# A change to a kernel

A Trainium2 kernel in raw Bass. Each change is traced through the code before it is run; then its result is given, and at the end why.

## The inputs

From the reference program:

~~~python
D_MODEL = 1024
BATCH = 1
SEQ = 256
DEPTH = 1
DEC_BATCH = 8
DEC_SEQ = 1
PAST_LEN = 1024
PAGE_SIZE = 128
HEAD_DIM = 64
NSA_HEADS = 8
NSA_GROUPS = 2
NSA_HPG = NSA_HEADS // NSA_GROUPS
CMP_BLK = 32
CMP_STRIDE = 16
SEL_BLK = 64
N_SEL = 16
WINDOW = 512
MOBA_HEADS = 8
MOBA_BLK = 256
MOBA_TOPK = 3
N_BUCKETS = 32
MAX_DISTANCE = 1024
PEER_HEADS = 8
PEER_N_KEYS = 128
PEER_HALF = 128
PEER_TOPK = 16
N_EXPERTS = PEER_N_KEYS * PEER_N_KEYS
NSA_QB = 64
MOBA_QB = 16
PEER_BLK = 256
DN_ALPHA = (2 * DEPTH) ** 0.25
DN_BETA = (8 * DEPTH) ** -0.25
LN_EPS = 1e-5
NEG = -1e30
SPLIT_SIZES = (NSA_HEADS * HEAD_DIM, 4 * NSA_GROUPS * HEAD_DIM, 2 * NSA_GROUPS * HEAD_DIM,
               3 * NSA_HEADS, MOBA_HEADS * HEAD_DIM, 2 * MOBA_HEADS * HEAD_DIM, 2 * D_MODEL)
N_IN = sum(SPLIT_SIZES)
kernel_name = 'hybrid_nsa_moba_peer_step'
_drawn_inputs = setup_inputs
def setup_inputs(seed: int = 0) -> dict:
    key = jax.random.key(seed)
    ks = jax.random.split(key, 24)
    f32 = jnp.float32
    n_pages = PAST_LEN // PAGE_SIZE
    n_pool = (DEC_BATCH * n_pages * 5) // 4
    win_len = min(WINDOW, PAST_LEN)
    def nrm(k, shape, scale):
        return jax.random.normal(k, shape, f32) * scale
    page_table = jax.random.permutation(ks[5], n_pool)[:DEC_BATCH * n_pages].reshape(DEC_BATCH, n_pages).astype(jnp.int32)
    return {
        'x_prompt': nrm(ks[0], (BATCH, SEQ, D_MODEL), 1.0),
        'x_sample': nrm(ks[1], (DEC_BATCH, DEC_SEQ, D_MODEL), 1.0),
        'cache_nsa': nrm(ks[2], (DEPTH, n_pool, PAGE_SIZE, 4, NSA_GROUPS, HEAD_DIM), 1.0),
        'cache_moba': nrm(ks[3], (DEPTH, n_pool, PAGE_SIZE, 2, MOBA_HEADS, HEAD_DIM), 1.0),
        'state_nsa_win': nrm(ks[4], (DEPTH, DEC_BATCH, win_len, 2, NSA_GROUPS, HEAD_DIM), 1.0),
        'page_table': page_table,
        'w_in': nrm(ks[6], (DEPTH, D_MODEL, N_IN), D_MODEL ** -0.5),
        'nsa_cmp_pe': nrm(ks[7], (DEPTH, 2, CMP_BLK, HEAD_DIM), 0.02),
        'nsa_cmp_w': nrm(ks[8], (DEPTH, 2, CMP_BLK, HEAD_DIM, HEAD_DIM), (CMP_BLK * HEAD_DIM) ** -0.5),
        'w_branch_a': nrm(ks[9], (DEPTH, NSA_HEADS * HEAD_DIM, D_MODEL), (NSA_HEADS * HEAD_DIM) ** -0.5),
        'w_branch_b': nrm(ks[10], (DEPTH, MOBA_HEADS * HEAD_DIM, D_MODEL), (MOBA_HEADS * HEAD_DIM) ** -0.5),
        'w_out': nrm(ks[11], (DEPTH, D_MODEL, D_MODEL), DN_BETA * D_MODEL ** -0.5),
        'ln1_g': 1.0 + nrm(ks[12], (DEPTH, D_MODEL), 0.02),
        'ln1_b': nrm(ks[13], (DEPTH, D_MODEL), 0.02),
        'peer_wq': nrm(ks[14], (DEPTH, D_MODEL, PEER_HEADS * 2 * PEER_HALF), D_MODEL ** -0.5),
        'peer_keys': nrm(ks[15], (DEPTH, PEER_HEADS, 2, PEER_N_KEYS, PEER_HALF), PEER_HALF ** -0.5),
        'peer_u': nrm(ks[16], (DEPTH, N_EXPERTS, D_MODEL), D_MODEL ** -0.5),
        'peer_v': nrm(ks[17], (DEPTH, N_EXPERTS, D_MODEL), DN_BETA),
        'ln2_g': 1.0 + nrm(ks[18], (DEPTH, D_MODEL), 0.02),
        'ln2_b': nrm(ks[19], (DEPTH, D_MODEL), 0.02),
        'rel_bias': nrm(ks[20], (N_BUCKETS, NSA_HEADS + MOBA_HEADS), 0.5),
    }
def setup_inputs(seed=0):
    import zlib
    import numpy as np
    out = dict(_drawn_inputs(seed))
    spreads = {}
    factors = {'nsa_cmp_pe': 3.829, 'ln2_g': 2.91, 'ln2_b': 2.842}
    for name, (base, spread) in spreads.items():
        noise = np.random.default_rng([zlib.crc32(name.encode()), seed]).standard_normal(out[name].shape)
        drawn = base * np.exp(spread * noise) if base else spread * noise
        out[name] = jnp.asarray(drawn.astype(out[name].dtype))
    for name, factor in factors.items():
        out[name] = (out[name] * factor).astype(out[name].dtype)
    return out
~~~

## The kernel

This version passes the check below. Parts that the changes do not touch are left out, as marked.

~~~python
import math
from contextlib import ExitStack
import concourse.bass as bass
from concourse import mybir
F32 = mybir.dt.float32
U32 = mybir.dt.uint32
I32 = mybir.dt.int32
ALU = mybir.AluOpType
ACT = mybir.ActivationFunctionType
AXX = mybir.AxisListType.X
P = 128
D = 1024
KD = D // P
TP = 256
NB = 8
T = TP + NB
HD = 64
NPAIR = 4
# ... lines 19 to 30 left out
T_QA, T_QB, T_KC, T_VC, T_KS, T_VS, T_KW, T_VW, T_KB, T_VB, T_GATE, T_MRG = 0, 4, 8, 9, 10, 11, 12, 13, 14, 18, 22, 23
# ... lines 32 to 35 left out
W_MRG = W_CONV + 2
W_BRANCH = W_MRG + 16
# ... lines 38 to 40 left out
RING = 8
PGRING = 3
PGW = 640
STRIP = 32
STRIPS = P // STRIP
UNROLL = 2
GROUPS = 8
HEAD_T = 2
SLOTS = 8
TURN_G = SLOTS // UNROLL
TURNS = P // 4 + 1
SAMPLE_TURN = P // 8 + 2 * HEAD_T
# ... lines 53 to 61 left out
BRANCH_BANK = (4, 6, 2, 4, 6, 2, 0, 4)
# ... lines 63 to 81 left out
def ring_slots():
    slots, before, loads, last, count = [], [], [], {}, {}
    for n in range(NW):
# ... lines 85 to 89 left out
        slot = n % RING if n < W_MRG else (n - W_MRG + 1) % PGRING if n < W_BRANCH else (n - W_BRANCH + PGRING) % RING
        if n >= W_BRANCH and n - W_BRANCH < RING and slot >= PGRING:
# ... lines 92 to 94 left out
        last[slot] = n
# ... lines 96 to 98 left out
W_SLOT, W_BEFORE, W_LOADS = ring_slots()
# ... lines 100 to 105 left out
class Chain:
    def __init__(self, eng, sem):
        self.eng, self.sem, self.base, self.off = eng, sem, 0, 0
# ... lines 109 to 112 left out
    def loose(self, ins):
        self.off += 1
        ins.then_inc(self.sem, 1)
    def settle(self):
        self.eng.wait_ge(self.sem, self.base + self.off)
    def enter(self, i, per, first=0):
        self.start, self.per = self.base + self.off, per
        self.base, self.off = i * per + (self.start - first * per), 0
# ... lines 121 to 123 left out
def hybrid_layer(nc, a):
    ctx = ExitStack()
    with ctx:
        def sb(name, shape, dt=F32):
            return ctx.enter_context(nc.sbuf_tensor(name, shape, dt))
        def sem(name):
            return ctx.enter_context(nc.semaphore(name))
        cst = sb("cst", [P, NCONST])
        x_n = sb("x_n", [P, 3, D])
        xT_r = sb("xT_r", [P, KD * T])
        feat_r = sb("feat_r", [P, NT_IN * T])
        kv_n = sb("kv_n", [P, 2, NKV, P])
        ring = sb("ring", [P, RING, D])
        big = sb("big", [P, 16384])
        pg_r = sb("pg_r", [P, NPG * PGW])
        ps = ctx.enter_context(nc.psum_tensor("ps", [P, 8, 512], F32))
# ... lines 140 to 145 left out
        feat = feat_r[:, :].rearrange("p (n t) -> p n t", t=T)
        xT = xT_r[:, :].rearrange("p (k t) -> p k t", t=T)
        ct = big[:, :].rearrange("p (a c g i n) -> p a c g i n", c=2, g=2, n=8, i=8)
        bias_p = pg_r[:, 0:4096].rearrange("p (h k) -> p h k", h=16)
        pages = ring[:, PGRING:RING, :].rearrange("p a b -> p (a b)").rearrange("p (g c) -> p g c", g=NPG)
# ... lines 151 to 158 left out
        w_out = [big[:, at:at + 4 * D].rearrange("p (n k) -> p n k", n=4) for at in (8192, 12288)]
# ... lines 160 to 162 left out
        bias_n = feat_r[:, (T_MRG + 14) * T:(T_MRG + 14) * T + 512]
# ... lines 164 to 172 left out
        mT = feat_r[:, 8 * T:16 * T].rearrange("p (k t) -> p k t", t=T)
        oT = feat_r[:, 0:KD * T].rearrange("p (k t) -> p k t", t=T)
        kc_dk = sb("kc_dk", [P, NB * NCMP_D])
        bc_keep = sb("bc_keep", [P, 240])
        x_flat = x_n[:, :, :].rearrange("p t d -> p (t d)")
# ... lines 178 to 186 left out
        lnT = sb("lnT", [P, 2, KD])
        vc_dT = big[:, 4608:4608 + NB * NCMP_D]
        kcx = feat_r[:, T_MRG * T:T_MRG * T + 576].rearrange("p (c g k) -> p c g k", c=2, g=2)
# ... lines 190 to 196 left out
        pnz = sb("pnz", [NB, 4, 4 * NB])
        scores = feat_r[:, 0:4096]
        scores_s = feat_r[:, 6144:8192]
        keysT = (feat_r[:, 16 * T:16 * T + D].rearrange("p (n k) -> p n k", n=8), pg_r[:, 4096:5120].rearrange("p (n k) -> p n k", n=8))
        h_rep = feat_r[:, 8192:9216]
        early = xT[:, :, P:2 * P]
# ... lines 203 to 208 stand in the diff
        cand = kv_flat[:, 2832:3088]
        oneh = kv_flat[:, 3088:3344]
        val = kv_flat[:, 3344:3376].rearrange("p (c k) -> p c k", c=2)
        idu = kv_flat[:, 3376:3408].bitcast(U32).rearrange("p (c k) -> p c k", c=2)
        idf = kv_flat[:, 3408:3440].rearrange("p (c k) -> p c k", c=2)
        fpos = kv_flat[:, 3440:3456].bitcast(U32)
        fi = kv_flat[:, 3456:3472].bitcast(U32)
        fif = kv_flat[:, 3472:3488]
        ea = kv_flat[:, 3488:3504]
        eb = kv_flat[:, 3504:3520]
        best = kv_flat[:, 3520:3552].rearrange("p (c k) -> p c k", c=2)
        bexp = kv_flat[:, 3552:3584].rearrange("p (c k) -> p c k", c=2)
# ... lines 221 to 242 left out
        w_used = sem("w_used")
        bias_in, biasd_in = sem("bias_in"), sem("biasd_in")
        proj_sb, gates_sb = sem("proj_sb"), sem("gates_sb")
# ... lines 246 to 265 left out
        m_sb, mix_sb, ln_in, h_sb, hT_mm, hT_sb = (
            sem(n) for n in ("m_sb", "mix_sb", "ln_in", "h_sb", "hT_mm", "hT_sb"))
        keys_in, q_sb, sc_mm, sc_sb = (sem(n) for n in ("keys_in", "q_sb", "sc_mm", "sc_sb"))
        fsub_sb, gexp_sb, e_sb, hs_out, gs_out, es_out, hrep_in, gks_in, eis_in = (
            sem(n) for n in ("fsub_sb", "gexp_sb", "e_sb", "hs_out", "gs_out", "es_out", "hrep_in", "gks_in", "eis_in"))
        idx_st, idx_go = sem("idx_st"), sem("idx_go")
        uv_in = [sem(f"uv_in{i}") for i in range(SLOTS)]
        dot_sb, v_used, gel_sb = sem("dot_sb"), sem("v_used"), sem("gel_sb")
        ss_out, ss_in = sem("ss_out"), sem("ss_in")
        diag_sb, nm_sb, y_sb, dve_go = sem("diag_sb"), sem("nm_sb"), sem("y_sb"), sem("dve_go")
# ... lines 276 to 281 stand in the diff
        MRG_BANK = [(3, 6, 3, 4, 3)[i] if i < 5 else i % 2 for i in range(16)]
        EXP_AFTER = (0, 0, 1, 1)
        MRG_BEHIND = [(6,), (7,), (8, 9), (10,), (11,), (12, 13), (14,), (15,)]
        win_mm = sem("win_mm")
        brt_mm, m0_sb, out0_mm = (sem(n) for n in ("brt_mm", "m0_sb", "out0_mm"))
        q0_mm, q0_sb, sc0_mm, sc0_sb = (sem(n) for n in ("q0_mm", "q0_sb", "sc0_mm", "sc0_sb"))
        wo_in, lnT_in = [sem("wo_in0"), sem("wo_in1")], sem("lnT_in")
        out_w, out_kv, out_y = sem("out_w"), sem("out_kv"), sem("out_y")
# ... lines 290 to 319 left out
        def _(sp):
            def weight(n):
                if W_BEFORE[n] is not None:
                    sp.wait_ge(w_used, W_BEFORE[n] + 1)
                sp.dma_start(ring[:, W_SLOT[n], :], a["wall"][n]).then_inc(w_in[W_SLOT[n]], 16)
            sp.dma_start(ring[:, 0, 0:D // 2], a["wall"][0][:, 0:D // 2]).then_inc(w0_in, 16)
            sp.dma_start(ring[:, 0, D // 2:], a["wall"][0][:, D // 2:]).then_inc(w_in[0], 16)
# ... lines 327 to 331 left out
            with sp.Fori(1, turns) as it:
                for j in range(RING):
                    sp.wait_ge(w_used, it * RING + (j + 1 - RING))
                    sp.dma_start(ring[:, j:j + 1, :], a["wall"][bass.ds(it * RING + j, 1), :, :].rearrange("a p c -> p a c")
# ... lines 336 to 339 left out
            sp.wait_ge(w_used, W_CONV)
            for half in range(2):
                if half == 0:
                    load_chunk(sp, range(4), 0, 0, 0, None, kv_in)
                    sp.dma_start(a["win_sample"][:, 0:511, :], a["win_state"][:, 1:512, :]).then_inc(out_w, 16)
                    sp.wait_ge(w_used, W_MRG)
# ... lines 346 to 356 left out
            for b in range(2, NB):
                load_values(sp, (0, 2), b)
                for i in MRG_BEHIND[b - 2]:
                    if W_MRG + i + PGRING < W_BRANCH:
# ... lines 361 to 364 left out
            for n in range(W_BRANCH, W_OUT):
# ... lines 366 to 370 left out
            sp.wait_ge(out_kv, 16 * 9)
            sp.dma_start(x_n[:, 0:2, :], a["x_prompt"].rearrange("(t p) d -> p t d", p=P)).then_inc(x_in, 16)
            sp.dma_start(x_n[0:NB, 2, :], a["x_sample"]).then_inc(x_in, 16)
# ... lines 374 to 383 left out
            sp.dma_start(h_scr, x_n[0:NB, 2, :]).then_inc(hs_out, 16)
# ... lines 385 to 399 left out
            for n, (out, rows) in enumerate(((a["y_prompt"][0:P, :], x_n[:, 0, :]), (a["y_sample"], x_n[0:NB, 2, :]), (a["y_prompt"][P:TP, :], x_n[:, 1, :]))):
# ... lines 401 to 405 left out
            sp.wait_ge(out_kv, 16 * 9)
        @block.gpsimd
        def _(pool):
# ... lines 409 to 412 left out
            with pool.Fori(0, NB * NPG - 2 * (T_MRG // 2)) as g:
                load_segment(pool, g, ct_in)
            pool.dma_start(bias_p, a["bias_p"].rearrange("p (h k) -> p h k", h=16)).then_inc(bias_in, 16)
            pool.wait_ge(w_used, W_MRG)
# ... lines 417 to 419 left out
            pool.wait_ge(proj_sb, T_MRG + 2)
# ... lines 421 to 423 left out
            for r in range(2):
                rows = slice(r * HD, (r + 1) * HD)
                for j in range(NPAIR):
                    st = j * STRIP + r
                    own(pool.tensor_scalar(qm[rows, st:st + (P + 2) * 7 + 1:P + 2], feat[rows, T_QB + j, TP:T], SCALE, None, ALU.mult))
                    st = j + 4 * r
                    own(pool.tensor_scalar(qa_r[rows, st:st + 72 * 7 + 1:72], feat[rows, T_QA + j, TP:T], SCALE, None, ALU.mult))
            own.settle()
            pool.engine_nop().then_inc(qbd_sb, 1)
            for half in range(2):
                with pool.Fori(1 - half, NB // 2) as i:
                    for r in range(2):
                        load_chunk(pool, range(2, 4), i * 2 + r, 4 * half, r, i + NB // 2 * half, kvp_in)
# ... lines 437 to 442 stand in the diff
                pool.wait_ge(idx_st, turn + 1)
                pool.sem_inc(idx_go, 1)
                for g in range(TURN_G):
                    if not zero:
                        pool.wait_ge(v_used, turn * SLOTS + (UNROLL * (g + 1) - SLOTS))
                        pool.sem_inc(idx_go, 1)
                    for s in range(UNROLL):
                        slot = g * UNROLL + s
                        if zero and slot in (4, 6):
                            pool.wait_ge(w_used, W_OUT + 4 * (slot // 2 - 1))
# ... lines 453 to 468 left out
        def _(act):
            for k in range(0, KD, 2):
                act.dma_start(xT[:, k:k + 2, :], a["xT"].rearrange("p (k t) -> p k t", t=T)[:, k:k + 2, :]).then_inc(xk_in[k // 2], 16)
            act.sem_inc(proj_sb, 2)
            act.wait_ge(pt_in, 16)
            with act.Fori(0, T_MRG // 2) as i:
                for j in range(2):
                    load_segment(act, i * 2 + (NB * NPG - 2 * (T_MRG // 2) + j), cta_in)
                    act.wait_ge(w_used, i * 2 + (j + 1))
                    nc.scalar.copy(feat[:, bass.ds(i * 2 + j, 1), :], ps[:, j:j + 1, 0:T]).then_inc(proj_sb, 1)
            act.wait_ge(w_used, T_MRG)
            nc.scalar.copy(feat[:, T_GATE, :], ps[:, 0, 0:T]).then_inc(proj_sb, 1)
            act.wait_ge(proj_sb, T_MRG + 2)
            for c in range(2):
                for g in range(2):
                    for r in range(2):
                        nc.scalar.copy(kcx[r * HD:(r + 1) * HD, c, g, 0:TP // 2],
                                       feat[g * HD:(g + 1) * HD, T_KC + c, r:TP:2]).then_inc(kcx_sb, 1)
            for g in range(1, 12, 2):
                if g == 3:
                    nc.scalar.activation(feat[:, T_GATE, :], feat[:, T_GATE, :], ACT.Sigmoid).then_inc(gates_sb, 1)
# ... lines 490 to 494 left out
                nc.scalar.copy(dst, src if g < 8 else src[0:NB]).then_inc(kvt_a, 1)
            act.wait_ge(kvt_a, 6)
            act.wait_ge(kvt_v, 6)
            for tt in range(2):
                r = slice(tt * P, (tt + 1) * P)
                for nm, lo, hi in (("nsa_prompt", 0, 4), ("win_prompt", 4, 6), ("moba_prompt", 6, 14)):
                    act.dma_start(a[nm][r, :].rearrange("p (n c) -> p n c", c=P), kv_n[:, tt, lo:hi, :]).then_inc(out_kv, 16)
            act.dma_start(a["nsa_sample"].rearrange("p (n c) -> p n c", c=P), smp_n[:, 0:4, :]).then_inc(out_kv, 16)
            act.dma_start(a["moba_sample"].rearrange("p (n c) -> p n c", c=P), smp_n[:, 6:14, :]).then_inc(out_kv, 16)
            act.dma_start(a["win_sample"][:, 511, :].rearrange("p (n c) -> p n c", c=P), smp_n[:, 4:6, :]).then_inc(out_kv, 16)
            own = Chain(act, act_own)
            for c in range(2):
                act.wait_ge(w_used, W_CONV + c + 1)
                for g in range(2):
                    src, dst = slice((1 - g) * HD, (2 - g) * HD), slice(g * HD, (g + 1) * HD)
                    lo = 1 - g
                    nc.scalar.copy(other_p[dst, c, :], ps[src, 1 + c, 18 * g + lo:18 * g + lo + 17]).then_inc(csh_sb, 1)
                    nc.scalar.copy(other[dst, c, :, :], ps[src, 4 + 2 * c + g, :].rearrange("p (b n) -> p b n", b=NB)[:, :, lo:lo + NCMP_D]
                                   ).then_inc(csh_sb, 1)
            def merge_copy(i):
                n = W_MRG + i
                act.wait_ge(w_used, n + 1)
                if i < MRG_AHEAD:
                    nc.scalar.copy(feat[:, T_MRG + i, :], ps[:, MRG_BANK[i], 0:T]).then_inc(proj_sb, 1)
                else:
                    nc.scalar.activation(feat[:, T_MRG + i, :], ps[:, MRG_BANK[i], 0:T], ACT.Sigmoid).then_inc(proj_sb, 1)
# ... lines 521 to 532 left out
            def turn(u, s):
# ... lines 534 to 536 left out
                nc.scalar.copy(pT[0:rows, 0:n], ps[0:rows, 2, 0:n]).then_inc(pt_a, 1)
# ... lines 538 to 548 left out
            done = MRG_EARLY
            for i, v in enumerate((pc, pm, psl, pw)):
                for _ in range(EXP_AFTER[i]):
                    merge_copy(done)
                    done += 1
# ... lines 554 to 557 left out
                if i == 0:
                    act.wait_ge(kev_sb, 2)
                    rows_of = psl[:, 0:1024].rearrange("p (s g k) -> p s g k", s=2, g=STRIPS)
                    for g in range(STRIPS):
                        for b in range(2):
                            nc.scalar.copy(rows_of[b * STRIP:(b + 1) * STRIP, :, g, :], by_page[g * STRIP:(g + 1) * STRIP, :, b, :]).then_inc(psl_sb, 1)
            for i in range(done, MRG_AHEAD):
                merge_copy(i)
            act.wait_ge(proj_sb, T_MRG + 2 + MRG_AHEAD)
            nc.scalar.activation(feat[:, T_MRG:T_MRG + MRG_AHEAD, :], feat[:, T_MRG:T_MRG + MRG_AHEAD, :], ACT.Sigmoid).then_inc(mgate_sb, 1)
# ... lines 568 to 573 left out
            def features(tt):
                act.wait_ge(hT_mm, tt + 1)
                r = P if tt < 2 else NB
                for k in range(KD if tt else KD // 2):
                    nc.scalar.activation(xT[:, k, tt * P:tt * P + r], ps[:, (0, 6, 0)[tt] + k // 4, (k % 4) * P:(k % 4) * P + r], ACT.Identity,
                                         bias=lnT[:, 1, k:k + 1], scale=lnT[:, 0, k:k + 1]).then_inc(hT_sb, 1)
            act.wait_ge(var_sb, 1)
            nc.scalar.sqrt(dev1[:, 0, 0:1], dev1[:, 1, 0:1]).then_inc(std_sb, 1)
            act.wait_ge(lnT_in, 16)
            features(0)
            def first_features(n):
                act.wait_ge(q0_mm, n + 1)
                if n >= 2:
                    act.wait_ge(sc0_mm, n - 1)
                nc.scalar.copy(qT2[:, n % 2, 0:P], ps[:, n % 2, 0:P]).then_inc(q0_sb, 1)
            def first_scores(n):
                act.wait_ge(sc0_mm, n + 1)
                at = rest[:, n, :] if n < 2 else early[:, n, :] if n < 8 else scores[:, n * P:(n + 1) * P]
                nc.scalar.copy(at, ps[:, 2 + n % 2, 0:P]).then_inc(sc0_sb, 1)
            def other_features(n):
                act.wait_ge(w_used, W_Q + n + 1)
                if n >= 2:
                    act.wait_ge(sc_mm, n - 1)
                nc.scalar.copy(qT2[:, n % 2, P:T], ps[:, n % 2, P:T]).then_inc(q_sb, 1)
            def other_scores(n):
                act.wait_ge(sc_mm, n + 1)
                nc.scalar.copy(scores[:, 2048 + n * P:2048 + (n + 1) * P], ps[:, 2 + n % 2, P:2 * P]).then_inc(sc_sb, 1)
                nc.scalar.copy(scores_s[0:NB, n * P:(n + 1) * P], ps[0:NB, 2 + n % 2, 2 * P:3 * P]).then_inc(sc_sb, 1)
# ... lines 602 to 606 left out
            def weights(g, q, weight_of, sample=False):
# ... lines 608 to 614 left out
                own.settle()
# ... lines 616 to 625 left out
                    act.wait_ge(nm_sb, found(tt, h))
                weights(h * GROUPS + (TURN_G * turn0(tt, h) + q), kept(tt, h, q),
                        lambda s: gk[:, tt, bass.ds(h * TOPK + (q * UNROLL + s), 1)])
            def heads(tt, lo, hi):
                with act.Fori(lo, hi) as h:
                    own.enter(h, GROUPS * UNROLL, lo)
# ... lines 632 to 654 stand in the diff
                    mix_features(6)
                    mix_features(7)
                if g - 1 in FIRST_AT:
                    first_features(FIRST_AT[g - 1])
                if g - 1 in OTHERS_AT:
                    other_features(OTHERS_AT[g - 1])
                if g - 2 in FIRST_AT:
                    first_scores(FIRST_AT[g - 2])
# ... lines 663 to 690 left out
        def _(pe):
            mm, tp = nc.tensor.matmul, nc.tensor.transpose
            def proj_body(it, tiles):
                for j in range(tiles):
# ... lines 695 to 699 left out
                    pe.wait_ge(proj_sb, it * RING + (j + 1))
                    for k in range(KD):
                        if initial and k % 2 == 0:
                            pe.wait_ge(xk_in[k // 2], 16)
                        if initial and k == KD // 2:
                            pe.wait_ge(w_in[0], 16)
                        last = mm(ps[:, j % 2, 0:T], ring[:, j, k * P:(k + 1) * P], xT[:, k, :], start=(k == 0), stop=(k == KD - 1))
                    last.then_inc(w_used, 1)
            full = T_MRG // RING
# ... lines 709 to 711 left out
            proj_body(full, T_MRG - full * RING)
            pe.wait_ge(proj_sb, T_MRG + 2)
            pe.wait_ge(cst_in, 16)
            def rows_of_keys(g):
# ... lines 716 to 718 left out
                for i in range(n):
                    t = KV0 + (g % 4) * 4 + i
                    if g < 8:
                        last = tp(ps[:, 2 + g % 2, i * P:(i + 1) * P], feat[:, t, (g // 4) * P:(g // 4 + 1) * P], ident)
                    else:
                        last = tp(ps[0:NB, 2 + g % 2, i * P:(i + 1) * P], feat[:, t, TP:T], ident)
# ... lines 725 to 727 left out
            pe.wait_ge(ct_in, 16 * (NB * NPG - 2 * (T_MRG // 2)))
            pe.wait_ge(cta_in, 16 * 2 * (T_MRG // 2))
            pe.wait_ge(pe_in, 16)
            for c in range(2):
                n = W_CONV + c
                pe.wait_ge(w_in[W_SLOT[n]], 16 * W_LOADS[n])
                if c:
                    pe.wait_ge(kvt_v, 6)
                for i in range(8):
                    w = ring[:, W_SLOT[n], i * P:(i + 1) * P]
                    for g in range(2):
                        mm(ps[:, 4 + 2 * c + g, :].rearrange("p (a n) -> p a n", n=8), w, ct[:, :, c, g, i, :], start=(i == 0), stop=(i == 7))
                    if c == 0 and i == 0:
                        pe.wait_ge(kcx_sb, 8)
                    last = mm(ps[:, 1 + c, 0:36].rearrange("p (g n) -> p g n", g=2), w,
# ... lines 743 to 746 left out
                    if c == 0 and i == 5:
                        pe.wait_ge(gates_sb, 1)
                        for tt in range(2):
                            gate = tp(ps[:, 0, tt * P:(tt + 1) * P], feat[:, T_GATE, tt * P:(tt + 1) * P], ident)
                        gate.then_inc(kvt_mm, 1)
                last.then_inc(w_used, 1)
            def merge_gate(i):
                n = W_MRG + i
                pe.wait_ge(w_in[W_SLOT[n]], 16 * W_LOADS[n])
                if i >= 2:
                    pe.wait_ge(proj_sb, T_MRG + 2 + (i - 1))
                for k in range(KD):
                    last = mm(ps[:, MRG_BANK[i], 0:T], ring[:, W_SLOT[n], k * P:(k + 1) * P], xT[:, k, :],
                              start=(k == 0), stop=(k == KD - 1))
                last.then_inc(w_used, 1)
# ... lines 762 to 770 left out
            def keys(s, j):
                if s == 0:
                    return kc_p[:, 0, 0:NCMP_P]
                return feat[:, {1: T_KS, 2: T_KW, 3: T_KB + j}[s], 0:TP]
            def scores(u, j, s):
# ... lines 776 to 778 left out
                q = feat[:, (T_QB if s == 3 else T_QA) + j, 0:TP]
# ... lines 780 to 818 left out
            def decode_scores(c):
# ... lines 820 to 832 left out
                at = b // 4 * STRIP
# ... lines 834 to 840 left out
            pe.wait_ge(proj_sb, T_MRG + 2 + 1)
# ... lines 842 to 857 left out
            for b, at in halves:
                mm(ps[at:at + STRIP, 4, 0:NCMP_D], qbd_a[:, b, at:at + STRIP], kc_dk[:, b * NCMP_D:(b + 1) * NCMP_D], start=b % 4 == 0, stop=b % 4 == 3,
                   tile_position=(0, at))
            pe.wait_ge(ez_sb, 1)
            mm(ps[:, 4, 64:65], ez[:, 2 * ROWS:], cst[:, C_ONE:C_ONE + 1], start=True, stop=True)
            for i in (1, 2):
                mm(ps[0:ROWS, 4, 64 + i:65 + i], ez[:, (i - 1) * ROWS:i * ROWS], cst[:, C_ONE:C_ONE + 1], start=True, stop=True)
            mm(ps[0:ROWS, 4, 72:75], gz[:, :], cst[0:24, C_B24:C_B24 + 3], start=True, stop=True).then_inc(sd_mm, 1)
            pe.wait_ge(winpg_in, 16)
            for b, at in halves:
                last = mm(ps[at:at + STRIP, 5, :], qbd_a[:, b, at:at + STRIP], win_k[:, b, :], start=b % 4 == 0, stop=b % 4 == 3, tile_position=(0, at))
# ... lines 869 to 871 left out
            mm(ps[0:ROWS, 2, 0:NCMP_D], cst[0:ROWS, C_GSUM:C_GSUM + ROWS], pc, start=True, stop=True).then_inc(imp_mm, 1)
# ... lines 873 to 886 left out
            mm(ps[0:NB, 6, 320:328], cst[:, C_SELM:C_SELM + 8], small[:, 64:72], start=True, stop=True)
            mm(ps[0:NB, 6, 328:344], cst[0:ROWS, C_SELB:C_SELB + 8], small[0:ROWS, 72:88], start=True, stop=True).then_inc(pnew_mm, 1)
            tp(ps[0:NCMP_D, 6, 256:320], pc, cst[0:ROWS, 0:ROWS]).then_inc(pdt_mm, 1)
            merge_gate(5)
            pe.wait_ge(proj_sb, T_MRG + 2 + 5)
            pe.wait_ge(pdt_sb, 1)
            pe.wait_ge(pnz_sb, 1)
            def add_own(b):
                pe.wait_ge(od_sb, b + 1)
                mm(ps[0:4 * NB, 2, 0:P], cst[:, C_ZJ + 28 - 4 * b:C_ZJ + 60 - 4 * b], sel_n[:, b % 2, :], start=b == 0, stop=b == NB - 1)
                mm(ps[0:NB, 3, :], cst[:, C_ZE + 7 - b:C_ZE + 15 - b], sel_m[:, b % 2, :], start=b == 0, stop=b == NB - 1).then_inc(oc_mm, 1)
                if b == 0:
                    for at, t in ((0, T_VS), (2, T_VW)):
                        for g in range(2):
                            mm(ps[0:4 * NB, 2, g * HD:(g + 1) * HD], pnz[:, at + g, :], smp_n[:, t - KV0, g * HD:(g + 1) * HD], start=False, stop=False)
                    mm(ps[0:NB, 3, :], ident[0:NB, 0:NB], new_m, start=False, stop=False)
            for b in range(NB):
# ... lines 904 to 911 left out
                for first in range(0, NPG, STRIPS):
                    for k in range(STRIPS):
                        g = first + k
                        if g % 2 == 0:
                            pe.wait_ge(vp_in[b % 2][g // 2], 32 * (b // 2 + 1))
                        mm(ps[strip[k], moba, :], pTm[:, g, rb], held[:, g, 0:512], start=first == 0, stop=first > 0, tile_position=(0, k * STRIP))
                    for k in range(STRIPS):
                        g = first + k
                        x = mm(ps[strip[k], nsa, 0:P], pTs[:, g, rb], held[:, g, 512:640], start=first == 0, stop=False, tile_position=(0, k * STRIP))
# ... lines 921 to 924 left out
                for k in range(STRIPS):
                    mm(ps[strip[k], nsa, 0:P], pTw[:, k, rb], win_v[:, b, k, :], start=False, stop=k > 0, tile_position=(0, k * STRIP))
                on = ps[strip[0], nsa, 0:P]
                mm(on, pTc[:, rb], vc_dn[:, b, :], start=False, stop=True).then_inc(od_mm, 1)
# ... lines 929 to 934 left out
            pe.wait_ge(proj_sb, T_MRG + 2 + 16)
            def branch(n, cols, bank, done):
                w = W_BRANCH + n
                for m in range(2):
                    for k in range(4):
                        last = mm(ps[:, bank + m, cols], ring[:, W_SLOT[w], (m * 4 + k) * P:(m * 4 + k + 1) * P], oT[:, m * 4 + k, cols],
                                  start=(k == 0), stop=(k == 3))
                last.then_inc(done, 1)
            first, others = slice(0, P), slice(P, T)
            for n in range(8):
                w = W_BRANCH + n
                pe.wait_ge(w_in[W_SLOT[w]], 16 * W_LOADS[w])
                if n >= 2:
                    pe.wait_ge(m0_sb, n - 1)
                branch(n, first, 4 + 2 * (n % 2), brt_mm)
# ... lines 950 to 955 left out
            for c in range(2):
                pe.wait_ge(wo_in[c], 16)
                for k in range(KD):
                    last = mm(ps[:, c, :], mT[:, k, first], w_out[c][:, :, k * P:(k + 1) * P], start=(k == 0), stop=(k == KD - 1))
                last.then_inc(out0_mm, 1)
            def rows_to_features(tt):
                r = P if tt < 2 else NB
                pe.wait_ge(nrm_sb, tt + 1)
                for half in range(2):
                    for i in range(4):
                        k = half * 4 + i
                        last = tp(ps[:, (0, 6, 0)[tt] + half, i * P:i * P + r], x_n[0:r, tt, k * P:(k + 1) * P], ident[0:r, 0:r])
                last.then_inc(hT_mm, 1)
            def features_times(n, cols, done):
                w = W_Q + n
                for k in range(KD):
                    last = mm(ps[:, n % 2, cols], ring[:, W_SLOT[w], k * P:(k + 1) * P], xT[:, k, cols], start=(k == 0), stop=(k == KD - 1))
                last.then_inc(done, 1)
            def keys_of(n):
                return keysT[n // 8][:, n % 8, :]
            def first_query(n):
                w = W_Q + n
                pe.wait_ge(w_in[W_SLOT[w]], 16 * W_LOADS[w])
                if n >= 2:
                    pe.wait_ge(q0_sb, n - 1)
                features_times(n, first, q0_mm)
            def first_keys(n):
                pe.wait_ge(q0_sb, n + 1)
                if n >= 2:
                    pe.wait_ge(sc0_sb, n - 1)
# ... lines 986 to 993 stand in the diff
            rows_to_features(0)
            other_branch(2)
            pe.wait_ge(hT_sb, KD)
            first_query(0)
            first_query(1)
            pe.wait_ge(keys_in, 32)
            pe.wait_ge(m_sb, 3)
            first_keys(0)
            first_keys(1)
            other_branch(3)
# ... lines 1004 to 1018 stand in the diff
                    pe.wait_ge(mix_sb, n - 1)
                for tt in (1, 2):
                    r = P if tt < 2 else NB
                    last = tp(ps[0:r, 2 + n % 2, tt * P:(tt + 1) * P], mixT[:, n % 2, (tt - 1) * P:(tt - 1) * P + r], ident)
                last.then_inc(mixt_mm, 1)
            for n in range(8):
                if n >= 2:
                    pe.wait_ge(mixt_sb, n - 1)
                for k in range(KD):
                    last = mm(ps[:, n % 2, others], w_out[n // 4][:, n % 4, k * P:(k + 1) * P], mT[:, k, others], start=(k == 0), stop=(k == KD - 1))
# ... lines 1029 to 1034 stand in the diff
                if n == 0:
                    pe.wait_ge(hT_sb, 3 * KD)
                if n >= 2:
                    pe.wait_ge(q_sb, n - 1)
                features_times(n, others, w_used)
            def other_keys(n):
                pe.wait_ge(q_sb, n + 1)
                if n >= 2:
                    pe.wait_ge(sc_sb, 2 * (n - 1))
                for tt in (1, 2):
                    r = P if tt < 2 else NB
                    last = mm(ps[0:r, 2 + n % 2, tt * P:(tt + 1) * P], qT2[:, n % 2, tt * P:tt * P + r], keys_of(n), start=True, stop=True)
                last.then_inc(sc_mm, 1)
            def residual(tt):
                for c in range(2):
                    if tt < 2:
                        mm(ps[:, 4 + 2 * tt + c, :], alpha_id, x_n[:, tt, c * 512:(c + 1) * 512], start=True, stop=False)
                    else:
                        mm(ps[0:NB, c, :], alpha_id[0:NB, 0:NB], x_n[0:NB, 2, c * 512:(c + 1) * 512], start=True, stop=False)
            def add_row(tt, at, slot, c, stop):
                row = uv_rows[:, slot, D + c * 512:D + (c + 1) * 512]
                if tt < 2:
                    return mm(ps[:, 4 + 2 * tt + c, :], at, row, start=False, stop=stop)
                return mm(ps[0:NB, c, :], at, row, start=False, stop=stop)
# ... lines 1059 to 1074 left out
            def add_last_rows():
                pe.wait_ge(diag_sb, SLOTS * TURNS)
                at = kept(1, 7, GROUPS - 1)
                for s in range(UNROLL):
                    last = add_row(1, diag[:, at, s, :], SLOTS - UNROLL + s, 0, s == UNROLL - 1)
                last.then_inc(sum0_mm, 1)
                for s in range(UNROLL):
                    add_row(1, diag[:, at, s, :], SLOTS - UNROLL + s, 1, s == UNROLL - 1).then_inc(v_used, 1)
            pe.wait_ge(h_sb, 1)
            residual(0)
            for g in range(ITEM_HEADS * GROUPS):
# ... lines 1086 to 1094 left out
                if g - 1 in FIRST_AT:
                    pe.wait_ge(sc_sb, 2 * sum(at < g - 1 for at in OTHERS_AT))
                    first_keys(FIRST_AT[g - 1])
                if g - 1 in OTHERS_AT:
                    pe.wait_ge(sc0_sb, 4 + sum(at < g - 1 for at in FIRST_AT))
                    other_keys(OTHERS_AT[g - 1])
                if g in FIRST_AT:
                    pe.wait_ge(q_sb, sum(at < g for at in OTHERS_AT))
                    first_query(FIRST_AT[g])
                if g in OTHERS_AT:
                    pe.wait_ge(q0_sb, 4 + sum(at < g for at in FIRST_AT))
# ... lines 1106 to 1108 left out
            pe.wait_ge(q0_sb, 16)
# ... lines 1110 to 1127 left out
        def _(dve):
# ... lines 1129 to 1145 left out
            for r in range(2):
# ... lines 1147 to 1149 left out
                q = lambda t: feat[rows, t:t + 4, TP:T]
                own.loose(STT(ez[rows, 2 * ROWS:].rearrange("p (j b r) -> p j b r", j=NPAIR, r=2)[:, :, 0:NB, r], q(T_QB), SCALE,
                              feat[rows, T_KB:T_KB + 4, TP:T], ALU.mult, ALU.mult))
                for i, t in ((1, T_KS), (2, T_KW)):
                    own.loose(STT(put(i)[:, 4 * r:4 * r + 4, :], q(T_QA), SCALE,
                        feat[rows, t:t + 1, TP:T].broadcast_to([HD, 4, NB]), ALU.mult, ALU.mult))
            own.loose(TT(gz[:, :].rearrange("p (b h) -> p b h", h=8), feat[0:24, T_GATE, TP:T].unsqueeze(2).broadcast_to([24, NB, 8]),
                   cst[0:24, C_M24:C_M24 + 8].unsqueeze(1).broadcast_to([24, NB, 8]), ALU.mult))
            own.settle()
            v.engine_nop().then_inc(ez_sb, 1)
            for c in range(2):
# ... lines 1161 to 1165 left out
                for g in range(2):
                    dst = (kc_dk[:, :], vc_dT)[c].rearrange("p (b n) -> p b n", b=NB)
                    STT(dst[half[g]], ps[half[g], 4 + 2 * c + g, :].rearrange("p (b n) -> p b n", b=NB)[:, :, g:g + NCMP_D],
                        kc_p[half[g], c, 16:17], other[half[g], c, :, :], ALU.add, ALU.add).then_inc(comp_sb, 1)
# ... lines 1170 to 1211 left out
            def weigh(u, j, s):
# ... lines 1213 to 1232 left out
                else:
                    own(TT(o_part[:, :].rearrange("p (t r d) -> p t r d", t=2, r=2), src, wb, ALU.mult))
                    TT(out, out, o_part[:, :].rearrange("p (t r d) -> p t r d", t=2, r=2), ALU.add).then_inc(o_sb, 1)
# ... lines 1236 to 1324 left out
            dve.wait_ge(proj_sb, T_MRG + 2 + 4)
            v.memset(ps[:, 4:6, :], 0.0).then_inc(strips_zero, 1)
            dve.wait_ge(pmt_mm, 1)
            for half in range(2):
                to = pTm[:, 4 * half:4 * half + 4, :].rearrange("p g (b j r) -> p g b j r", b=NB, j=NPAIR)
# ... lines 1330 to 1360 left out
            dve.wait_ge(mgate_sb, 1)
            dve.wait_ge(proj_sb, T_MRG + 2 + 16)
            dve.wait_ge(out_kv, 16 * 9)
            first, others = slice(0, P), slice(P, T)
            def gate_sum(n, cols, bank, done):
# ... lines 1366 to 1369 left out
                dve.sem_inc(done, 1)
# ... lines 1371 to 1378 left out
            def gate_sum_others(lo, hi):
                for n in range(lo, hi):
                    dve.wait_ge(w_used, W_BRANCH + n + 1)
                    gate_sum(n, others, BRANCH_BANK[n], m_sb)
# ... lines 1383 to 1391 left out
            TS(dev1[:, 1, 0:1], mean_var[:, 0, 1:2], EPS, None, ALU.add).then_inc(var_sb, 1)
# ... lines 1393 to 1395 left out
            TS(x_n[:, 0, :], x_n[:, 0, :], mean_var[:, 0, 0:1], dev1[:, 1, 0:1], ALU.subtract, ALU.mult).then_inc(nrm_sb, 1)
# ... lines 1397 to 1399 left out
            for k in range(KD // 2, KD):
                TS(xT[:, k, 0:P], ps[:, 1, (k % 4) * P:(k % 4 + 1) * P], lnT[:, 0, k:k + 1], lnT[:, 1, k:k + 1], ALU.mult, ALU.add).then_inc(hT_sb, 1)
            gate_sum_others(2, 3)
            def mix_others(lo, hi):
                for n in range(lo, hi):
                    dve.wait_ge(mixt_mm, n + 1)
                    cols = slice(n * P, (n + 1) * P)
                    own.loose(STT(x_n[:, 1, cols], x_n[:, 1, cols], ALPHA, ps[:, 2 + n % 2, P:2 * P], ALU.mult, ALU.add))
                    own.loose(STT(x_n[0:NB, 2, cols], x_n[0:NB, 2, cols], ALPHA, ps[0:NB, 2 + n % 2, 2 * P:3 * P], ALU.mult, ALU.add))
                    own.settle()
                    dve.sem_inc(mix_sb, 1)
# ... lines 1411 to 1415 left out
            def other_variances():
# ... lines 1417 to 1420 left out
                TS(dev1[:, 1, 1:3], mean_var[:, 1:3, 1], EPS, None, ALU.add).then_inc(var_sb, 1)
            def norm_rows(tt):
# ... lines 1423 to 1426 left out
                TS(x_n[0:r, tt, :], x_n[0:r, tt, :], mean_var[0:r, tt, 0:1], dev1[0:r, 1, tt:tt + 1], ALU.subtract, ALU.mult).then_inc(nrm_sb, 1)
            def layer_rows(tt):
                r = P if tt < 2 else NB
                own(TT(x_n[0:r, tt, :], x_n[0:r, tt, :], ln_rows[0:r, 0, :], ALU.mult))
                own(TT(x_n[0:r, tt, :], x_n[0:r, tt, :], ln_rows[0:r, 1, :], ALU.add))
                dve.sem_inc(h_sb, 1)
            norms = [2]
            def layer_norm(tt, src, summed):
                r = P if tt < 2 else NB
                xr = x_n[0:r, tt, :]
# ... lines 1437 to 1439 left out
                own.settle()
                own(v.bn_aggr(stats[0:r, 12:14], stats[0:r, 0:12].rearrange("p (a b) -> p a b", a=2)))
                TS(stats[0:r, 14:15], stats[0:r, 13:14], EPS, None, ALU.add).then_inc(var_sb, 1)
# ... lines 1443 to 1446 left out
                for c in range(2):
                    half = slice(c * 512, (c + 1) * 512)
                    STT(xr[:, half], xr[:, half], stats[0:r, 14:15], ln_rows[0:r, 3, half], ALU.mult, ALU.add).then_inc(y_sb, 1)
            def find(tt, h, part):
# ... lines 1451 to 1454 left out
                def largest(k):
# ... lines 1456 to 1458 left out
                    own.settle()
# ... lines 1460 to 1462 left out
                    own.settle()
                if part == 0:
# ... lines 1465 to 1474 left out
                    own.settle()
                elif part == 1:
                    largest(8)
                    own.loose(v.tensor_copy(idf[0:r], idu[0:r]))
                    own(TT(cand[0:r].rearrange("p (i j) -> p i j", i=16), val[0:r, 0, :].unsqueeze(2).broadcast_to([r, 16, 16]),
                           val[0:r, 1:2, :].broadcast_to([r, 16, 16]), ALU.add))
# ... lines 1481 to 1493 left out
                else:
                    io = cst[0:r, C_IDX:C_IDX + 16].unsqueeze(1).broadcast_to([r, 16, 16])
                    oh = oneh[0:r].rearrange("p (k i) -> p k i", k=16)
                    for half, dst in ((0, ea), (1, eb)):
# ... lines 1498 to 1504 left out
                        own(v.tensor_reduce(dst[0:r], oh, AXX, ALU.add))
                    own(STT(ea[0:r], ea[0:r], 128.0, eb[0:r], ALU.mult, ALU.add))
# ... lines 1507 to 1514 left out
            def dot(g, q, turn, hrow):
                if not (isinstance(g, int) and g < GROUPS):
                    dve.wait_ge(gel_sb, g + (1 - GROUPS))
                for s in range(UNROLL):
                    slot = (q % TURN_G) * UNROLL + s
                    dve.wait_ge(uv_in[slot], turn * 16 + 16)
                    v.tensor_tensor_reduce(out=uv_rows[:, slot, 0:D], in0=uv_rows[:, slot, 0:D], in1=hrow, scale=1.0, scalar=0.0,
                                           op0=ALU.mult, op1=ALU.add, accum_out=dots[:, q, s:s + 1]).then_inc(dot_sb, 1)
            def head(tt, h, before, after, scored={}):
                for q in range(GROUPS):
                    if q in scored:
                        dve.wait_ge(sc0_sb, scored[q])
# ... lines 1527 to 1541 left out
                    for job in before.get(q, ()):
                        find(*job)
                    dot(h * GROUPS + (TURN_G * turn0(tt, h) + q), kept(tt, h, q), h * HEAD_T + (turn0(tt, h) + q // TURN_G), x_n[:, tt, :])
# ... lines 1545 to 1548 left out
                     {6: [(tt, h + 1, h + (NH + 3) if tt else h + 2)]}, {} if tt else {6: h * 2 + 6})
            def heads(tt, lo, hi, per):
                with dve.Fori(lo, hi) as h:
                    own.enter(h, per, lo)
                    steady(tt, h)
                own.leave(hi - lo)
# ... lines 1555 to 1577 stand in the diff
            dot(5, 5, 1, x_n[:, 0, :])
            normalise(0, 1, 2)
            dve.wait_ge(sc0_sb, 6)
            find(0, 2, 0)
            dot(6, 6, 1, x_n[:, 0, :])
            find(0, 2, 1)
            dot(7, 7, 1, x_n[:, 0, :])
            steady(0, 1)
            head(0, 2, {0: [(0, 3, 2)], 1: [(0, 3, 3)], 7: [(0, 4, 0), (0, 4, 1)]}, {6: [(0, 3, 4)]}, {7: 10})
            at = own.base + own.off
            steady(0, 3)
            per = own.base + own.off - at
# ... lines 1590 to 1595 left out
            at = own.base + own.off
            steady(1, 0)
            per = own.base + own.off - at
            def tile_out(tt):
                src = ps[0:NB, 0:2, :] if tt == 2 else ps[:, 4 + 2 * tt:6 + 2 * tt, :]
                done = (v_used, SLOTS * (P // 8, TURNS, SAMPLE_TURN + 1)[tt])
                layer_norm(tt, src.rearrange("p a b -> p (a b)"), ((sum0_mm, 1) if tt == 1 else done, done))
# ... lines 1603 to 1605 left out
            for q in range(TURN_G):
                dot(TURN_G * SAMPLE_TURN + q, q, SAMPLE_TURN, h_rep)
# ... lines 1608 to 1623 left out
def shape_constants(np):
# ... lines 1625 to 1631 left out
    c[:, C_MASKC:C_MASKC + 2] = (dist_c[:, 0] >= 0).T
# ... lines 1633 to 1650 left out
def kernel(**inputs):
# ... lines 1652 to 1657 left out
    cols = lambda lo, n: w[:, lo:lo + n]
    wq_a = cols(0, 512).reshape(D, 8, 64)[:, pair].reshape(D, 512)
    gate = cols(1280, 24).reshape(D, 8, 3)[:, pair].reshape(D, 24)
    gate = np.concatenate([gate, np.zeros((D, P - 24), np.float32)], axis=1)
    w_feat = np.concatenate([wq_a, cols(1304, 512), cols(512, 512), cols(1024, 256), cols(1816, 1024), gate, cols(2840, 2048)], axis=1)
# ... lines 1663 to 1669 left out
    wall = np.concatenate([tiles(w_feat)[:T_MRG], conv.reshape(2, P, D), tiles(w_feat)[T_MRG:], tiles(branch), tiles(i["w_out"][0]), tiles(i["peer_wq"][0])], axis=0)
# ... lines 1671 to 1692 left out
    bias_d = np.stack([np.concatenate([tab_dec[back, 0:ROWS].T, np.zeros((P - ROWS, PAST + 1), np.float32)]), tab_dec[back, ROWS:].T], axis=1)
# ... lines 1694 to 1696 left out
    arrays = {
        "bias_p": bias_p, "bias_n": bias_n, "bias_d": bias_d.reshape(P, 2 * (PAST + 1)), "consts": consts,
        "xT": x_all.T.reshape(KD, P, T).transpose(1, 0, 2).reshape(P, KD * T),
# ... lines 1700 to 1723 left out
~~~

## The check

Each version is built for the chip and then run in the instruction-level simulator with its race detector on. The run must end, and the outputs must be finite and agree with the reference within bounds. A version can fail by a data race, a semaphore race, a deadlock, NaN or inf, wrong values, a read of memory that it has not written, or a refusal by the build. The simulator fills memory that was never written with NaN and refuses most reads of bytes that still belong to an earlier tile.

## Change 1, to the kernel above

~~~diff
--- before.py
+++ after.py
@@ -203,6 +203,7 @@
         kv_flat = kv_n[:, :, :, :].rearrange("p t n c -> p (t n c)")
         diag = kv_flat[:, 0:2048].rearrange("p (g s k) -> p g s k", g=GROUPS, s=UNROLL)
         mtmp = kv_flat[:, 1256:1256 + T]
+        part_of = kv_flat[:, 0:5 * 2 * (T - P)].rearrange("p (n m t) -> p n m t", n=5, m=2)
         mixT = kc_dk[:, 0:2 * (T - P)].rearrange("p (r t) -> p r t", r=2)
         qT2 = kv_flat[:, 2048:2048 + 2 * T].rearrange("p (r t) -> p r t", r=2)
         rest = kv_flat[:, 2576:2832].rearrange("p (c k) -> p c k", c=2)
@@ -276,6 +277,7 @@
         sum0_mm = sem("sum0_mm")
         nrm_sb, csh_sb = sem("nrm_sb"), sem("csh_sb")
         var_sb, std_sb = sem("var_sb"), sem("std_sb")
+        ocp_sb, mp_sb = sem("ocp_sb"), sem("mp_sb")
         mgate_sb, mixt_mm, mixt_sb, kev_sb = (sem(n) for n in ("mgate_sb", "mixt_mm", "mixt_sb", "kev_sb"))
         MRG_EARLY = 2
         MRG_AHEAD = 6
@@ -437,6 +439,15 @@
             pool.dma_start(win_v, a["win_vr"].rearrange("b p c -> p b c")).then_inc(winv_in, 16)
             for b in range(NB):
                 load_values(pool, (1, 3), b)
+            pool.wait_ge(mgate_sb, 1)
+            pool.wait_ge(proj_sb, T_MRG + 2 + 16)
+            for n in range(3, 8):
+                to = mT[:, n, P:T]
+                pool.wait_ge(ocp_sb, 2 * (n - 2))
+                own.loose(pool.tensor_tensor(to, part_of[:, n - 3, 0, :], feat[:, T_MRG + n, P:T], ALU.mult))
+                own.loose(pool.tensor_tensor(part_of[:, n - 3, 1, :], part_of[:, n - 3, 1, :], feat[:, T_MRG + 8 + n, P:T], ALU.mult))
+                own.settle()
+                pool.tensor_tensor(to, to, part_of[:, n - 3, 1, :], ALU.add).then_inc(mp_sb, 1)
             def fetch_turn(turn, half, idx_ap):
                 zero = isinstance(turn, int) and turn == 0
                 pool.tensor_copy(idx_r[:, half, :], idx_ap).then_inc(idx_st, 1)
@@ -632,23 +643,31 @@
                     for q in range(GROUPS):
                         head_group(tt, h, q)
                 own.leave(hi - lo)
+            def other_parts(n):
+                act.wait_ge(w_used, W_BRANCH + n + 1)
+                for m in range(2):
+                    nc.scalar.copy(part_of[:, n - 3, m, :], ps[:, BRANCH_BANK[n] + m, P:T]).then_inc(ocp_sb, 1)
             first_features(0)
             first_features(1)
             first_scores(0)
             first_scores(1)
-            first_features(2)
-            first_features(3)
+            act.wait_ge(out_kv, 16 * 9)
+            for n in range(3, 8):
+                other_parts(n)
             expert_exps(1, 0)
-            first_scores(2)
-            first_scores(3)
             def mix_features(n):
                 act.wait_ge(w_used, W_OUT + n + 1)
                 if n >= 2:
                     act.wait_ge(mixt_mm, n - 1)
                 nc.scalar.copy(mixT[:, n % 2, :], ps[:, n % 2, P:T]).then_inc(mixt_sb, 1)
-            act.wait_ge(out_kv, 16 * 9)
-            for n in range(6):
+            for n in range(4):
                 mix_features(n)
+            first_features(2)
+            first_features(3)
+            mix_features(4)
+            mix_features(5)
+            first_scores(2)
+            first_scores(3)
             for g in range(ITEM_HEADS * GROUPS):
                 head_group(0, *divmod(g, GROUPS))
                 if g == 0:
@@ -986,8 +1005,10 @@
                 mm(ps[:, 2 + n % 2, first], qT2[:, n % 2, first], keys_of(n), start=True, stop=True).then_inc(sc0_mm, 1)
             pe.wait_ge(oTd_sb, 1)
             def other_branch(n):
-                if n in (3, 4, 7):
-                    pe.wait_ge(m_sb, n - 2 if n < 7 else 4)
+                if n in (3, 4):
+                    pe.wait_ge(m_sb, n - 2)
+                if n == 7:
+                    pe.wait_ge(ocp_sb, 2)
                 branch(n, others, BRANCH_BANK[n], w_used)
             other_branch(0)
             other_branch(1)
@@ -1004,15 +1025,10 @@
             other_branch(4)
             pe.wait_ge(sc0_sb, 2)
             other_branch(5)
-            first_query(2)
-            first_query(3)
-            pe.wait_ge(q0_sb, 4)
+            pe.wait_ge(q0_sb, 2)
             other_branch(6)
             other_branch(7)
-            pe.wait_ge(m_sb, 6)
-            first_keys(2)
-            first_keys(3)
-            pe.wait_ge(m_sb, 8)
+            pe.wait_ge(mp_sb, 5)
             def mix_rows(n):
                 pe.wait_ge(mixt_sb, n + 1)
                 if n >= 2:
@@ -1029,6 +1045,12 @@
                 last.then_inc(w_used, 1)
                 if n:
                     mix_rows(n - 1)
+                if n == 3:
+                    first_query(2)
+                    first_query(3)
+                if n == 5:
+                    first_keys(2)
+                    first_keys(3)
             def other_query(n):
                 w = W_Q + n
                 pe.wait_ge(w_in[W_SLOT[w]], 16 * W_LOADS[w])
@@ -1555,23 +1577,22 @@
             dve.wait_ge(sc0_sb, 2)
             for part in range(4):
                 find(0, 0, part)
-            gate_sum_others(3, 8)
             own(TS(alpha_id, ident, ALPHA, None, ALU.mult))
             dve.wait_ge(ln_in, 64)
             dve.wait_ge(hT_mm, 1)
             layer_rows(0)
             normalise(0, 0, 1)
-            dve.wait_ge(sc0_sb, 4)
-            find(0, 1, 0)
             mix_others(0, 2)
             dot(0, 0, 0, x_n[:, 0, :])
             mix_others(2, 4)
+            dot(1, 1, 0, x_n[:, 0, :])
+            dve.wait_ge(sc0_sb, 4)
+            find(0, 1, 0)
+            mix_others(4, 6)
             find(0, 1, 1)
-            dot(1, 1, 0, x_n[:, 0, :])
-            mix_others(4, 6)
-            find(0, 1, 2)
             dot(2, 2, 0, x_n[:, 0, :])
             mix_others(6, 8)
+            find(0, 1, 2)
             dot(3, 3, 0, x_n[:, 0, :])
             find(0, 1, 3)
             dot(4, 4, 1, x_n[:, 0, :])
~~~

### Trace

1. Hunks in order.
   - Buffers: `part_of` is a new view of `kv_flat` columns 0 to 1360 (5·2·136).
   - Semaphores: `ocp_sb` and `mp_sb` are new.
   - Pool: waits for the gates, then for n=3..7 does two multiplies and an add into `mT[:, n, P:T]`.
   - ACT: `other_parts(3..7)` copies branch banks to `part_of`. The `out_kv` wait moves up. The order becomes mix 0..3, features 2,3, mix 4,5, scores 2,3.
   - PE `other_branch`: branch 7 waits `ocp_sb` 2 instead of `m_sb` 4.
   - PE middle: `first_query(2)`, `first_query(3)`, `first_keys(2)`, `first_keys(3)` leave. The waits `q0_sb` 4, `m_sb` 6 and `m_sb` 8 go with them. `q0_sb` 2 and `mp_sb` 5 come in.
   - PE output loop: queries 2,3 follow n=3 and keys 2,3 follow n=5, in banks 0,1 and 2,3.
   - DVE: `gate_sum_others(3, 8)` goes, and `find(0, 1, *)` moves behind the early mixes.

2. `part_of` against its neighbours. The last piece, n=7 m=1, sits at columns 1224 to 1360; `mtmp` starts at 1256. Can DVE still be using `mtmp`? PE passes `pe.wait_ge(m_sb, 3)` before `other_branch(3)`, and ACT copies n=7 only after `w_used` reaches `W_BRANCH + 8`. The remaining gate sums are n=0..2, so `m_sb` 3 closes it. The old `kv_n` rows are being stored by six of the nine DMAs (6 + 3), and ACT now waits `out_kv, 16 * 9` ahead of the copies. `diag` also covers these columns, but ACT writes it in the head groups, behind `mix_features`. Those wait on matmuls that PE issues after `mp_sb` 5, so Pool's reads have ended.

3. Pool counts. For n=3 the wait is `2 * (n - 2)` = 2, for n=5 it is 6, for n=7 it is 10. ACT increments twice per n in order, so each value covers that n's two copies. Both products are `own.loose`, and `own.settle()` stands before the add, which also answers the Trainium skill's GPSIMD warning that consecutive Pool instructions do not order the cores against each other. All operands are SBUF, so Pool's lack of PSUM access does not matter. `mp_sb` ends at 5, and PE waits 5. `mT` rows 0..2 come from DVE under `m_sb` 3.

4. Branch banks. n=3 uses 4,5; n=4 uses 6,7; n=5 uses 2,3; n=6 uses 0,1; n=7 uses 4,5. Branch 7 waits `ocp_sb` 2, both reads of n=3. Branch 6 waits `q0_sb` 2, so features 0 and 1 have been read out of banks 0 and 1. Branch 5 keeps `sc0_sb` 2. `mp_sb` 5 implies all ten copies, so the output loop finds banks 0 to 3 read. No conflict so far.

5. Deadlock question. DVE's early mixes need PE `mix_rows`, which need ACT mixes 0..3; these need only PE n=0..3. PE n=4 waits `mixt_sb` 3 and n=5 waits 4, both met by ACT's first four. `mix_rows(4)` waits `mix_sb` 3, given in `mix_others(2, 4)` behind `dot(0, ...)`, which uses slots 0 and 1; Pool's printed extra waits are on slots 4 and 6 only. `sc0_sb` 4 needs `first_keys(3)` after PE n=5, and DVE waits for it only after `mix_others(2, 4)`. No cycle appears in the printed lines. Other waits on `m_sb` above 3 may stand in left-out lines; none is printed.

6. Queries inside the output loop. Output n writes `ps[:, n % 2, others]`, and ACT `mix_features(n)` reads the same columns. After n=3, `mix_rows(2)` waits `mixt_sb` 3, so mixes 0..2 are read. Then `first_query(2)` writes bank 0, columns 0:128; mix 2 was bank 0's last reader, so this is ordered.
   `first_query(3)` writes bank 1, columns 0:128. Which wait says that `mix_features(3)`, reading bank 1 columns 128:264, has ended? That would be `mixt_sb` 4. The query waits only `w_in` and `q0_sb` 2, which features 0 and 1 already met. The ACT read and the PE write of one bank, all quadrants, are unordered.

7. The return direction. After the queries ACT reads bank 0 in `first_features(2)` and bank 1 in `first_features(3)`. PE n=4 writes bank 0 after `mixt_sb` 3, met before; nothing waits `q0_sb` 3. PE n=5 writes bank 1 after `mixt_sb` 4, which ACT gives before either feature copy. Both pairs are unordered. The columns are disjoint, so no value is overwritten. The removed `pe.wait_ge(q0_sb, 4)` had ordered these copies ahead of later writes to banks 0 and 1.

8. Keys inside the loop. After n=5, `mix_rows(4)` waits `mix_sb` 3, so DVE has read mixes 0..2. `first_keys(2)` writes bank 2 columns 0:128, last read by mix 2, or filled by `mix_rows(4)` just before. DVE reads mix 4 only after `sc0_sb` 4, so bank 2 is ordered on the DVE side.
   `first_keys(3)` writes bank 3. DVE `mix_others` for n=3 reads `ps[:, 3, P:2 * P]` and would be covered by `mix_sb` 4, but the keys wait only `q0_sb` 4 and `sc0_sb` 2. DVE begins that read directly after the increment that releases PE, so an overlap in time is plausible here.
   `mix_rows(5)`, after n=6, writes bank 3 after `mixt_sb` 6 and `mix_sb` 4. ACT's `first_scores(3)` follows mix 5, so it may still be reading bank 3 then.

9. Does disjointness of columns excuse these? The Trainium skill's PSUM page says that a collision is by bank and 32-partition quadrant, that disjoint columns of a bank still collide, and that semaphores should guard by bank. The printed code elsewhere orders by bank: `pe.wait_ge(q_sb, sum(at < g for at in OTHERS_AT))` stands before `first_query(FIRST_AT[g])`, whose columns differ from the other features'. The new places have no such wait.

10. Operand and first-read check. The ACT copies are PSUM to SBUF in fp32. The Pool gates are covered by `mgate_sb` and `proj_sb` T_MRG + 18. Each piece of `part_of` is written whole before Pool reads it. Nothing points to NaN or wrong values.

11. Weighing. The data path is counted correctly and no cycle shows. The faults are missing same-bank orders, among them `first_query(3)` against `mix_features(3)`, outputs 4 and 5 against `first_features(2)` and `first_features(3)`, `first_keys(3)` against `mix_others` n=3, and `mix_rows(5)` against `first_scores(3)`. The first is met earliest. The forecast is a PSUM bank conflict reported as a data race. The doubt is whether the detector judges by bank when bytes are disjoint; if it does not, the version should pass.

Verdict before the run: it fails with a data race (chance of passing: 36 in 100).

### Result

The version failed with a data race.

~~~text
PsumBankConflict: PSUM bank conflict (core 0): Activation READ(ps) and the earlier PE WRITE(ps) both use PSUM bank 1, partitions 0-31, and nothing orders them: the earlier instruction is PE instruction #1252 and engine Activation is only synchronized with PE instructions through #1241.
Prior Instruction I-5749 :  PE Matmult wait:S[q0_sb]>=2 out=[dt.float32@ps_set+512:[[4096, 128], [1, 128]]] in=[dt.float32@xT_r_set:[[2112, 128], [1, 128]], dt.float32@ring_set+6144:[[8192, 128], [1, 128]]] start_tensor_calc=True stop_tensor_calc=False tile_size=(128, 128) tile_position=(0, 0) 
Current Instruction I-2766 : ACT TensorCopy wait:S[mixt_mm]>=2 out=[dt.float32@kc_dk_set+136:[[504, 128], [1, 136]]] in=[dt.float32@ps_set+640:[[4096, 128], [1, 136]]]  update:S[mixt_sb]++1
~~~

## Trying a fix

Step 6: PE #1252, `first_query(3)`, writes bank 1 at `ps_set+512` under `q0_sb` 2; Activation, synchronized through #1241, reads `ps_set+640` in `mix_features(3)`. It needs `mixt_sb` 4. Steps 7 and 8 need `q0_sb` 4, `mix_sb` 4 and `sc0_sb` 4.

~~~diff
--- before.py
+++ after.py
@@ -1048,8 +1048,12 @@
                 if n == 3:
                     first_query(2)
+                    pe.wait_ge(mixt_sb, 4)
                     first_query(3)
+                    pe.wait_ge(q0_sb, 4)
                 if n == 5:
                     first_keys(2)
+                    pe.wait_ge(mix_sb, 4)
                     first_keys(3)
+                    pe.wait_ge(sc0_sb, 4)
             def other_query(n):
                 w = W_Q + n
~~~

The four waits order every printed read and write of banks 0 to 3 around the moved queries and keys. Each count is reachable: ACT gives `mixt_sb` 4, then `q0_sb` 4, before mix 4; DVE gives `mix_sb` 4 before it waits for `sc0_sb` 4; ACT gives the latter after mix 5. The remaining risk is a second fault in left-out lines, such as a wait on `m_sb` above 3 or an order that the removed waits had carried. Chance of passing: 80 in 100.

The patched version passed the check.

The pass confirms that the four waits leave no conflict that the check sees and no deadlock. The patched version was not run on a chip. The patch cures the fault and keeps the move. It waits somewhat early: output 4 needs only `q0_sb` 3, and `sc0_sb` 4 is first needed by `mix_rows(5)`, so output 6 is ordered behind the score copies without need. No wait was tested alone.

## Why change 1 failed

The rule comes from the Trainium skill's PSUM page: two engines must not touch one PSUM bank and quadrant unordered, even in disjoint columns.

Before the change both queries preceded the output loop, with `pe.wait_ge(q0_sb, 4)` behind them and the ACT copies in the same order.

A chip is exposed too: overlapping accesses raise `PSUM_COLLISION` and corrupt reads. Whether they overlap in time was not run.

The trace in hindsight. The forecast before the first run was right. Step 6 decided it.

The result settles the doubt in step 11: the checker judges by bank although columns 0 to 128 and 128 to 264 are disjoint.

Steps 7 and 8 named further pairs: outputs 4 and 5 against `first_features(2)` and `first_features(3)`, `first_keys(3)` against the n=3 mix, and `mix_rows(5)` against `first_scores(3)`. None was reported, since the run stopped first. The patched version orders them all, so its pass does not show which of them the checker would have reported. Step 5 rested partly on left-out lines for `m_sb`, and said so; the pass shows no deadlock there.

To carry over. When matmul groups are moved into a loop that reuses their PSUM banks, check for each bank and 32-partition quadrant that waits order the two engines' accesses, reads and writes, in both directions, even where the columns are disjoint.
